# A change to a kernel

A Trainium2 kernel in raw Bass. Each change is traced through the code before it is run; then its result is given, and at the end why.

## The inputs

From the reference program:

~~~python
D_MODEL = 1024
BATCH = 1
SEQ = 1024
DEPTH = 2
D_MIX = D_MODEL
RMS_EPS = 1e-6
GLA_HEADS = 4
GLA_WIDTH = D_MIX // 2
GLA_DV = GLA_WIDTH // GLA_HEADS
GLA_DK = GLA_DV // 2
GLA_KDIM = GLA_HEADS * GLA_DK
GLA_GATE_RANK = 16
GLA_GATE_NORM = 16.0
GLA_CHUNK = 64
GMLP_HEADS = 4
GMLP_WIDTH = D_MIX // 4
GMLP_DH = GMLP_WIDTH // GMLP_HEADS
GMLP_CHUNK = 128
CONV_GROUPS = 4
CONV_WIDTH = D_MIX // 4
CONV_K = 3
PROJ_SIZES = (GLA_KDIM, GLA_KDIM, GLA_WIDTH, GLA_WIDTH, GLA_GATE_RANK,
              GMLP_WIDTH, GMLP_WIDTH,
              CONV_WIDTH, CONV_WIDTH, CONV_WIDTH)
D_IN = sum(PROJ_SIZES)
N_GROUPS = 4
EXPERTS_PER_GROUP = 8
N_EXPERTS = N_GROUPS * EXPERTS_PER_GROUP
TOP_K = 2
D_EXPERT = D_MODEL // 4
MOE_BLOCK = 128
kernel_name = "hymba_gla_gmlp_shortconv_hiermoe"
_drawn_inputs = setup_inputs
def setup_inputs(seed: int = 0) -> dict:
    key = jax.random.key(seed)
    ks = jax.random.split(key, 24)
    L, D = DEPTH, D_MODEL
    def nrm(k, shape, scale):
        return jax.random.normal(k, shape, dtype=jnp.float32) * scale
    return {
        'x': nrm(ks[0], (BATCH, SEQ, D), 1.0),
        'attn_norm': 1.0 + nrm(ks[1], (L, D), 0.02),
        'w_in': nrm(ks[2], (L, D, D_IN), D ** -0.5),
        'w_gk_up': nrm(ks[3], (L, GLA_GATE_RANK, GLA_KDIM), GLA_GATE_RANK ** -0.5),
        'b_gk': nrm(ks[4], (L, GLA_KDIM), 0.1),
        'gla_norm': 1.0 + nrm(ks[5], (L, GLA_DV), 0.02),
        'gmlp_norm': 1.0 + nrm(ks[6], (L, GMLP_WIDTH), 0.02),
        'w_spatial': nrm(ks[7], (L, GMLP_HEADS, GMLP_CHUNK, GMLP_CHUNK), GMLP_CHUNK ** -0.5),
        'b_spatial': 1.0 + nrm(ks[8], (L, GMLP_HEADS, GMLP_CHUNK), 0.02),
        'w_conv': nrm(ks[9], (L, CONV_K, CONV_WIDTH), CONV_K ** -0.5),
        'w_out': nrm(ks[10], (L, D_MIX, D), D_MIX ** -0.5),
        'ffn_norm': 1.0 + nrm(ks[11], (L, D), 0.02),
        'w_router_group': nrm(ks[12], (L, D, N_GROUPS), D ** -0.5),
        'b_router_group': nrm(ks[13], (L, N_GROUPS), 0.01),
        'w_router_expert': nrm(ks[14], (L, D, N_EXPERTS), D ** -0.5),
        'b_router_expert': nrm(ks[15], (L, N_EXPERTS), 0.01),
        'w_gate': nrm(ks[16], (L, N_EXPERTS, D, D_EXPERT), D ** -0.5),
        'w_up': nrm(ks[17], (L, N_EXPERTS, D, D_EXPERT), D ** -0.5),
        'w_down': nrm(ks[18], (L, N_EXPERTS, D_EXPERT, D), D_EXPERT ** -0.5),
        'final_norm': 1.0 + nrm(ks[19], (D,), 0.02),
    }
def setup_inputs(seed=0):
    import zlib
    import numpy as np
    out = dict(_drawn_inputs(seed))
    spreads = {}
    factors = {}
    for name, (base, spread) in spreads.items():
        noise = np.random.default_rng([zlib.crc32(name.encode()), seed]).standard_normal(out[name].shape)
        drawn = base * np.exp(spread * noise) if base else spread * noise
        out[name] = jnp.asarray(drawn.astype(out[name].dtype))
    for name, factor in factors.items():
        out[name] = (out[name] * factor).astype(out[name].dtype)
    return out
~~~

## The kernel

This version passes the check below. Parts that the changes do not touch are left out, as marked.

~~~python
from contextlib import ExitStack
import concourse.bass as bass
from concourse import mybir
F32 = mybir.dt.float32
F32R = mybir.dt.float32r
I32 = mybir.dt.int32
U32 = mybir.dt.uint32
ALU = mybir.AluOpType
ACT = mybir.ActivationFunctionType
AX_X = mybir.AxisListType.X
P = 128
EPS = 1e-6
BANK = 512
GLA_HEADS, DK, DV, RANK, CHUNK = 4, 64, 128, 16, 64
# ... lines 15 to 18 left out
COL_Q, COL_V = 0, 2 * KDIM
COL_G = COL_V + GLA_W
COL_GK = COL_G + GLA_W
COL_VG = COL_GK + RANK + GM_W
COL_CONV = COL_VG + GM_W
D_IN = COL_CONV + 3 * CONV_W
N_GROUPS, PER_GROUP = 4, 8
N_EXP = N_GROUPS * PER_GROUP
TOP_K = 2
EMPTY = 8192.0
def build(nc, x, attn_norm, w_in, w_gk_up, b_gk, gla_norm, gmlp_norm, w_spatial, b_spatial, w_conv,
          w_out, ffn_norm, w_router_group, b_router_group, w_router_expert, b_router_expert,
          w_gate, w_up, w_down, final_norm, out):
    DEPTH = attn_norm.shape[0]
    _, SEQ, D = x.shape
    DX = w_gate.shape[3]
    KT = D // P
    NT = SEQ // P
    HALVES = 2
    HT_ = NT // HALVES
    HTOK = HT_ * P
# ... lines 40 to 46 stand in the diff
    h_dram = nc.dram_tensor("h_rows", (SEQ, D), F32, kind="Internal").ap()
    y_dram = nc.dram_tensor("y_rows", (ASSIGN, D), F32, kind="Internal").ap()
    y_view = y_dram.rearrange("(k j p) d -> j p k d", k=TOP_K, p=P)
    with ExitStack() as whole:
        def sb(name, shape, dt=F32, ctx=whole):
            return ctx.enter_context(nc.sbuf_tensor(name, shape, dt))
        X = sb("X", [P, NT, D])
        ident = sb("ident", [P, P])
        causal = sb("causal", [P, P], I32)
        scan_keep = sb("scan_keep", [P, 2 * HTOK])
        before = sb("before", [P, P])
        ones = sb("ones", [P, P])
        iota_row = sb("iota_row", [P, P])
        assign1 = sb("assign1", [P, NT, TOP_K])
        minus_half = sb("minus_half", [P, 16])
        eps_tile = sb("eps_tile", [P, 1])
        state = sb("state", [P, NCH + 1, 2, DV])
        halo = sb("halo", [P, 2, CONV_K - 1])
        Wtok = sb("Wtok", [P, NT, TOP_K])
        slot_tok = sb("slot_tok", [P, NCOL], I32)
# ... lines 67 to 72 stand in the diff
                programs(block)
            numbers = sorted(s.num for s in sems)
            nc.all_engine_barrier(sems_to_clear=range(numbers[0], numbers[-1] + 1))
        def chain(eng, sem):
            count = [0]
            def link(ins):
                count[0] += 1
                ins.then_inc(sem, 1)
                eng.wait_ge(sem, count[0])
            return link
        with ExitStack() as ctx:
            s_x = ctx.enter_context(nc.semaphore("x_loaded"))
            s_pool = ctx.enter_context(nc.semaphore("pool_step"))
            def setup(block):
                @block.sync
                def _(sp):
                    sp.dma_start(X[:], x_rows).then_inc(s_x, 16)
                    sp.wait_ge(s_x, 16)
                @block.gpsimd
                def _(pool):
                    link = chain(pool, s_pool)
                    g = nc.gpsimd
                    link(g.memset(ident[:], 0.0))
                    link(g.affine_select(out=ident[:], in_=ident[:], compare_op=ALU.not_equal, fill=1.0, base=0,
# ... lines 97 to 124 left out
        def mixer_half(L, half):
            with ExitStack() as ctx:
                RAW, SPLIT = 4, 5
# ... lines 128 to 167 left out
                def sem(name):
                    sems.append(ctx.enter_context(nc.semaphore(name)))
                    return sems[-1]
                param = {n: sem(f"{n}_loaded") for n in ("gain", "gk", "gla", "gm", "spw", "spb", "conv")}
                raw_loaded = [sem(f"raw_loaded{i}") for i in range(RAW)]
                w_hi_ready, w_lo_ready = sem("w_hi_ready"), sem("w_lo_ready")
                chunk_used = sem("chunk_used")
                tile_ready = sem("tile_ready")
                bank_read = [sem(f"bank_read{i}") for i in range(8)]
                act_step, dve_step = sem("act_step"), sem("dve_step")
                sumsq, rstd_in, rstd_ready = sem("sumsq"), sem("rstd_in"), sem("rstd_ready")
                xn_ready, hT_tr, hT_hi_ready = sem("xn_ready"), sem("hT_transposed"), sem("hT_hi_ready")
                sp_masked = sem("sp_masked")
                gl_ready, gl_tr, gk_ready = sem("gl_ready"), sem("gl_transposed"), sem("gk_ready")
                abs_ready, soft_ready = sem("abs_ready"), sem("soft_ready")
                cum_ready, exp_ready, gated = sem("cum_ready"), sem("exp_ready"), sem("qk_gated")
                kd_tr, scores, kv_done, o_done = sem("kd_transposed"), sem("scores"), sem("kv_done"), sem("o_done")
                head_ms, head_rstd, og_ready = sem("head_ms"), sem("head_rstd"), sem("og_ready")
                og_tr, m_hi_ready = sem("og_transposed"), sem("m_hi_ready")
                vg_ms, vg_rstd, vg_normed = sem("vg_ms"), sem("vg_rstd"), sem("vg_normed")
                mixed, um_tr, conv_split = sem("spatial_mixed"), sem("um_transposed"), sem("conv_split")
# ... lines 189 to 193 left out
                OUT_K = [6, 0, 1, 2, 3, 7, 4, 5]
# ... lines 195 to 206 left out
                def tile_done(eng, name, j):
                    if j == tiles_of[name] - 1:
                        eng.wait_ge(chunk_used, KT * (group_no[name] + 1))
                    else:
                        eng.wait_ge(tile_ready, first_tile[name] - group_no[name] + j + 1)
                def tile_read(eng, name, j):
                    t = first_tile[name] + j
                    eng.wait_ge(bank_read[t % RING], t // RING + 2)
                def mixer_read(eng, b, use):
                    eng.wait_ge(bank_read[b], (order6 if b == 6 else order7).index(use) + 1)
                def chunk_source(name, k):
                    if name.startswith("out"):
                        c0 = BANK * int(name[3])
                        rows = OUT_K[k]
                        return w_out[bass.ds(L, 1), rows * P:(rows + 1) * P, c0:c0 + BANK].rearrange("a p c -> (a p) c")
                    rows = w_in[bass.ds(L, 1), k * P:(k + 1) * P, :]
# ... lines 223 to 228 left out
                def mixer(block):
                    @block.sync
                    def _(sp):
                        sp.dma_start(gain_col[:], attn_norm[bass.ds(L, 1)].rearrange("a p k -> (a p) k")
                                     ).then_inc(param["gain"], 16)
                        for n, (name, kind, k, ncols) in enumerate(chunks):
                            if n >= RAW:
                                sp.wait_ge(w_lo_ready, n - RAW + 1)
# ... lines 237 to 239 left out
                            sp.dma_start(dst, chunk_source(name, k)).then_inc(raw_loaded[n % RAW], 16)
# ... lines 241 to 256 left out
                    def _(pool):
                        g = nc.gpsimd
                        def split(n):
                            ncols = chunks[n][3]
                            raw = w_raw[:, n % RAW, 0:ncols]
                            hi = w_hi[:, n % SPLIT, 0:ncols]
                            pool.wait_ge(w_hi_ready, n + 1)
                            g.tensor_tensor(w_lo[:, n % SPLIT, 0:ncols], raw, hi.bitcast(F32),
                                            ALU.subtract).then_inc(w_lo_ready, 1)
# ... lines 266 to 284 left out
                    def _(pe):
                        mm, tr = nc.tensor.matmul, nc.tensor.transpose
# ... lines 287 to 327 left out
                        def kv_tile(i):
# ... lines 329 to 332 left out
                            for h in range(GLA_HEADS):
                                part = slice(DK * (h % 2), DK * (h % 2) + DK)
                                for c in range(2):
                                    rows = slice(c * CHUNK, (c + 1) * CHUNK)
# ... lines 337 to 340 left out
                        def out_tile(i):
                            claim(6, f"o{i}")
                            claim(7, f"o{i}")
                            for h in range(GLA_HEADS):
                                part = slice(DK * (h % 2), DK * (h % 2) + DK)
                                cols = slice((h // 2) * DV, (h // 2 + 1) * DV)
                                mm(banks[6 + h % 2][:, cols], PT[:, h, :], V[:, i, h * DV:(h + 1) * DV],
                                   start=True, stop=False)
                                for c in range(2):
                                    rows = slice(c * CHUNK, (c + 1) * CHUNK)
# ... lines 351 to 391 left out
                        for name, kind, tiles, ncols in GROUPS:
                            src_hi, src_lo = (mT_hi, mT_lo) if name.startswith("out") else (hT_hi, hT_lo)
                            for kk in range(KT):
# ... lines 395 to 407 left out
                                hi, lo = w_hi[:, n % SPLIT, :], w_lo[:, n % SPLIT, :]
                                for j in range(tiles):
# ... lines 410 to 418 left out
                                    else:
                                        cols = slice(j * P, (j + 1) * P)
# ... lines 421 to 430 left out
                    def _(act):
# ... lines 432 to 435 left out
                        def high_to(name, k):
                            for n in range(emitted[0], at(name, k) + 1):
# ... lines 438 to 441 left out
                                a(w_hi[:, n % SPLIT, 0:ncols], w_raw[:, n % RAW, 0:ncols], ACT.Copy).then_inc(w_hi_ready, 1)
# ... lines 443 to 450 left out
                        for k in range(KT):
                            act.wait_ge(hT_tr, k + 1)
                            a(hT_hi[:, k, :], banks[k][:], ACT.Copy, scale=gain_col[:, k:k + 1]).then_inc(hT_hi_ready, 1)
                        def tile_out(dst, name, j, func, cols=slice(0, BANK)):
                            t = first_tile[name] + j
                            a(dst, bank_of(t)[:, cols], func).then_inc(bank_read[t % RING], 1)
                        high_to("qk", 2)
                        for i in range(HT_):
                            tile_done(act, "gk_u", i)
                            a(GL[:, i, :], bank_of(first_tile["gk_u"] + i)[:, 0:RANK], ACT.Copy).then_inc(gl_ready, 1)
# ... lines 461 to 464 left out
                        a(glT, banks[6][0:RANK, :], ACT.Copy).then_inc(bank_read[6], 1)
# ... lines 466 to 478 left out
                        for b in range(2):
                            act.wait_ge(kd_tr, b + 1)
                            a(KD[:, 2 * b:2 * b + 2, :].rearrange("p i c -> p (i c)"), banks[6 + b][:],
                              ACT.Copy).then_inc(bank_read[6 + b], 1)
# ... lines 483 to 508 left out
                        def conv_out(f):
# ... lines 510 to 516 left out
                            a(mT_hi[:, 6 + f, :], Z[:, f, :], ACT.Copy).then_inc(m_hi_ready, 1)
# ... lines 518 to 520 left out
                        for h in range(GLA_HEADS):
                            high_to("conv1", 3 + h)
                            act.wait_ge(og_tr, h + 1)
                            a(mT_hi[:, h, :], banks[6 + h % 2][:], ACT.Copy, scale=gla_gain[:]).then_inc(m_hi_ready, 1)
# ... lines 525 to 527 left out
                        for f in range(2):
                            act.wait_ge(um_tr, f + 1)
                            a(mT_hi[:, 4 + f, :], banks[6 + f][:], ACT.Copy).then_inc(m_hi_ready, 1)
                        high_to("out1", KT - 1)
                    @block.vector
                    def _(dve):
# ... lines 534 to 537 left out
                        v.tensor_scalar(ss[:], ss[:], 1.0 / D, EPS, ALU.mult, ALU.add).then_inc(rstd_in, 1)
                        dve.wait_ge(rstd_ready, 1)
                        for i in range(HT_):
                            v.tensor_scalar(xn[:, i, :], X[:, bass.ds(half * HT_ + i, 1), :].rearrange("p a d -> p (a d)"),
                                            rs[:, i:i + 1], None, ALU.mult).then_inc(xn_ready, 1)
# ... lines 543 to 565 left out
                        v.scalar_tensor_tensor(out=flat(Q), in0=flat(Q), scalar=DK ** -0.5, in1=flat(E1),
                                               op0=ALU.mult, op1=ALU.mult).then_inc(gated, 1)
                        dve.wait_ge(exp_ready, 2)
                        v.tensor_tensor(flat(K), flat(K), flat(E2), ALU.mult).then_inc(gated, 1)
                        dve.wait_ge(gated, 2)
                        by_chunk = lambda t: t[:].rearrange("p f (n c) -> p (f n) c", c=CHUNK)
                        v.tensor_tensor(by_chunk(Z), by_chunk(K),
                                        by_chunk(E1)[:, :, CHUNK - 1:CHUNK].broadcast_to([P, 2 * NCH, CHUNK]),
                                        ALU.mult).then_inc(gated, 1)
# ... lines 575 to 605 left out
                        v.tensor_scalar(hs[:], hs[:], 1.0 / DV, EPS, ALU.mult, ALU.add).then_inc(head_ms, 1)
# ... lines 607 to 611 left out
                        v.tensor_scalar(gs[:], gs[:], 1.0 / GM_DH, EPS, ALU.mult, ALU.add).then_inc(vg_ms, 1)
                        dve.wait_ge(head_rstd, 1)
                        for i in range(HT_):
# ... lines 615 to 618 left out
                            v.tensor_tensor(O[:, i, :], O[:, i, :], GG[:, i, :], ALU.mult).then_inc(og_ready, 1)
                        def conv(f):
# ... lines 621 to 636 left out
                            v.tensor_tensor(mT_lo[:, 6 + f, :], Z[:, f, :], mT_hi[:, 6 + f, :].bitcast(F32),
                                            ALU.subtract).then_inc(conv_split, 1)
# ... lines 639 to 665 left out
                        for f in range(2):
                            dve.wait_ge(m_hi_ready, GLA_HEADS + 2 + f + 1)
                            v.tensor_tensor(mT_lo[:, 4 + f, :], banks[6 + f][:], mT_hi[:, 4 + f, :].bitcast(F32),
                                            ALU.subtract).then_inc(bank_read[6 + f], 1)
                        for g in range(2):
                            for i in range(HT_):
# ... lines 672 to 674 left out
                                v.tensor_tensor(xs, xs, bank_of(t)[:], ALU.add).then_inc(bank_read[t % RING], 1)
                phase(sems, mixer)
        def route(L):
            with ExitStack() as ctx:
# ... lines 679 to 715 left out
                low = local("low", [P, NT * TOP_K])
                high = local("high", [P, NT * TOP_K])
# ... lines 718 to 724 left out
                np_f = local("np_f", [P, 1])
                np_i = local("np_i", [P, 1], I32)
                sems = []
                def sem(name):
                    sems.append(ctx.enter_context(nc.semaphore(name)))
                    return sems[-1]
                gain_loaded, router_loaded = sem("ffn_gain_loaded"), sem("router_loaded")
                row_stored = [sem("row_stored0"), sem("row_stored1")]
                sumsq, rstd_in, rstd_ready = sem("sumsq8"), sem("rstd_in8"), sem("rstd_ready8")
                row_ready, row_tr, rowT_act, rowT_dve = sem("row_ready"), sem("row_tr"), sem("rowT_act"), sem("rowT_dve")
                logits, logits_read = sem("logits"), sem("logits_read")
                dve_step, act_step = sem("dve_step8"), sem("act_step8")
                g_dif_ready, g_exp_ready = sem("g_dif_ready"), sem("g_exp_ready")
                e_dif_ready, e_exp_ready = sem("e_dif_ready"), sem("e_exp_ready")
                mc_ready, ranked, hot_ready, hot_used = sem("mc_ready"), sem("ranked"), sem("hot_ready"), sem("hot_used")
                def program(block):
                    @block.sync
                    def _(sp):
                        sp.dma_start(gain[:], ffn_norm[bass.ds(L, 1), :].broadcast_to([P, D])).then_inc(gain_loaded, 16)
# ... lines 744 to 753 left out
                        for j in range(NT):
                            sp.wait_ge(row_ready, j + 1)
                            sp.dma_start(h_dram[j * P:(j + 1) * P, :], Hr[:, j % 2, :]).then_inc(row_stored[j % 2], 16)
                        for s in range(2):
                            sp.wait_ge(row_stored[s], 16 * (NT // 2))
# ... lines 759 to 763 left out
                    def _(act):
# ... lines 765 to 769 left out
                        for j in range(NT):
# ... lines 771 to 773 left out
                            a(HrT[:, j % 2, 0:BANK], banks[2 * (j % 2)][:], ACT.Copy).then_inc(rowT_act, 1)
# ... lines 775 to 779 left out
                    def _(pe):
                        mm, tr = nc.tensor.matmul, nc.tensor.transpose
# ... lines 782 to 808 left out
                        mm(banks[7][:, 0:N_EXP], ones[:], MC[:, NT, :], start=True, stop=True).then_inc(ranked, 1)
# ... lines 810 to 814 left out
                    def _(dve):
# ... lines 816 to 818 left out
                        v.tensor_scalar(ss[:], ss[:], 1.0 / D, EPS, ALU.mult, ALU.add).then_inc(rstd_in, 1)
# ... lines 820 to 823 left out
                        def row(j):
# ... lines 825 to 827 left out
                            v.scalar_tensor_tensor(out=Hr[:, j % 2, :], in0=X[:, j, :], scalar=rs[:, j:j + 1],
                                                   in1=gain[:], op0=ALU.mult, op1=ALU.mult).then_inc(row_ready, 1)
                        def row_T(j):
# ... lines 831 to 833 left out
                            v.tensor_copy(HrT[:, j % 2, BANK:], banks[2 * (j % 2) + 1][:]).then_inc(rowT_dve, 1)
# ... lines 835 to 852 left out
                        v.tensor_tensor(hot4[:], LG[:, :, 0:N_GROUPS], GM[:, :, 0:1].broadcast_to([P, NT, N_GROUPS]),
                                        ALU.subtract).then_inc(g_dif_ready, 1)
# ... lines 855 to 896 left out
                        link(v.scalar_tensor_tensor(out=rank[:], in0=base[:].unsqueeze(1).broadcast_to([P, NT, N_EXP]),
                                                    scalar=float(P), in1=banks[6][:, 0:NT * N_EXP]
                                                    .rearrange("p (j e) -> p j e", e=N_EXP), op0=ALU.mult, op1=ALU.add))
                        link(v.tensor_tensor(MR[:], M[:], rank[:].unsqueeze(2).broadcast_to([P, NT, TOP_K, N_EXP]),
                                             ALU.mult))
                        link(v.tensor_reduce(dest[:], MR[:].rearrange("p j k e -> p (j k) e"), AX_X, ALU.add))
                        link(v.tensor_copy(dest_i[:], dest[:]))
                        link(v.tensor_scalar(low_i[:], dest_i[:], P - 1, None, ALU.bitwise_and))
                        link(v.tensor_scalar(dest_i[:], dest_i[:], P.bit_length() - 1, None, ALU.arith_shift_right))
                        link(v.tensor_copy(low[:], low_i[:]))
                        link(v.tensor_copy(high[:], dest_i[:]))
                        for q in range(NT * TOP_K):
                            if q >= 4:
                                dve.wait_ge(hot_used, q - 3)
                            link(v.tensor_scalar(hot_p[:, q % 4, :], iota_row[:], low[:, q:q + 1], None, ALU.is_equal))
                            v.tensor_scalar(hot_b[:, q % 4, :], iota_row[:, 0:NCOL], high[:, q:q + 1],
                                            assign1[:, q // TOP_K, q % TOP_K:q % TOP_K + 1], ALU.is_equal, ALU.mult
                                            ).then_inc(hot_ready, 1)
                        link(v.tensor_tensor(cmp[:], nb_end[:].unsqueeze(1).broadcast_to([P, NCOL, N_EXP]),
                                             iota_row[:, 0:NCOL].unsqueeze(2).broadcast_to([P, NCOL, N_EXP]), ALU.is_le))
                        link(v.tensor_reduce(be_f[:], cmp[:], AX_X, ALU.add))
                        link(v.tensor_scalar(be_f[:], be_f[:], float(N_EXP - 1), None, ALU.min))
                        link(v.tensor_copy(blk_exp[:], be_f[:]))
# ... lines 920 to 925 stand in the diff
                        link(v.scalar_tensor_tensor(out=row_f[:], in0=row1[:], scalar=-1.0, in1=hole[:], op0=ALU.add,
                                                    op1=ALU.add))
                        link(v.tensor_copy(slot_row[:], row_f[:]))
                        link(v.tensor_scalar(hole[:], row_f[:], float(SEQ), -float(SEQ), ALU.is_ge, ALU.mult))
                        link(v.tensor_tensor(row_f[:], row_f[:], hole[:], ALU.add))
                        link(v.tensor_copy(slot_tok[:], row_f[:]))
                phase(sems, program)
# ... lines 933 to 945 stand in the diff
                sems = []
                def sem(name):
                    sems.append(ctx.enter_context(nc.semaphore(name)))
# ... lines 949 to 963 stand in the diff
                        count = pairs_of(sp)
                        with sp.Fori(0, count) as i:
# ... lines 966 to 978 stand in the diff
                        g = nc.gpsimd
                        last_row, last_assign = g.to_reg(SEQ - 1), g.to_reg(ASSIGN - 1)
                        def gather(s):
# ... lines 982 to 1091 stand in the diff
                YT = [sb(f"YT{s}", [P, TOP_K, D], F32, ctx) for s in range(4)]
                sems = [ctx.enter_context(nc.semaphore(f"y_loaded{s}")) for s in range(4)]
                y_loaded = sems[:]
                added, half_added = (ctx.enter_context(nc.semaphore(n)) for n in ("y_added", "y_half_added"))
                sems += [added, half_added]
                def program(block):
                    @block.sync
                    def _(sp):
                        for j in range(NT):
                            if j >= 4:
                                sp.wait_ge(added, j - 3)
                            sp.dma_start(YT[j % 4][:], y_view[j]).then_inc(y_loaded[j % 4], 16)
                    @block.vector
                    def _(dve):
                        for j in range(NT):
                            dve.wait_ge(y_loaded[j % 4], 16 * (j // 4 + 1))
                            for k in range(TOP_K):
                                ins = nc.vector.scalar_tensor_tensor(out=X[:, j, :], in0=YT[j % 4][:, k, :],
                                                                     scalar=Wtok[:, j, k:k + 1], in1=X[:, j, :],
                                                                     op0=ALU.mult, op1=ALU.add)
                                if k == 0:
# ... lines 1113 to 1116 left out
        def final():
            with ExitStack() as ctx:
# ... lines 1119 to 1125 left out
                def program(block):
                    @block.sync
                    def _(sp):
                        sp.dma_start(gain[:], final_norm.rearrange("(a d) -> a d", a=1).broadcast_to([P, D])
                                     ).then_inc(gain_loaded, 16)
                        for j in range(NT):
                            sp.wait_ge(out_ready, j + 1)
                            sp.dma_start(out_rows[:, j, :], X[:, j, :]).then_inc(stored, 16)
                        sp.wait_ge(stored, 16 * NT)
# ... lines 1135 to 1145 left out
                    def _(dve):
                        dve.wait_ge(sumsq, NT)
                        nc.vector.tensor_scalar(ss[:], ss[:], 1.0 / D, EPS, ALU.mult, ALU.add).then_inc(rstd_in, 1)
                        dve.wait_ge(rstd_ready, 1)
                        dve.wait_ge(gain_loaded, 16)
                        for j in range(NT):
                            nc.vector.scalar_tensor_tensor(out=X[:, j, :], in0=X[:, j, :], scalar=rs[:, j:j + 1],
                                                           in1=gain[:], op0=ALU.mult, op1=ALU.mult).then_inc(out_ready, 1)
# ... lines 1154 to 1189 left out
~~~

## The check

Each version is built for the chip and then run in the instruction-level simulator with its race detector on. The run must end, and the outputs must be finite and agree with the reference within bounds. A version can fail by a data race, a semaphore race, a deadlock, NaN or inf, wrong values, a read of memory that it has not written, or a refusal by the build. The simulator fills memory that was never written with NaN and refuses most reads of bytes that still belong to an earlier tile.

## Change 1, to the kernel above

~~~diff
--- before.py
+++ after.py
@@ -40,7 +40,7 @@
     NCH = HTOK // CHUNK
     ASSIGN = SEQ * TOP_K
     NBLK = ASSIGN // P + N_EXP
-    NCOL = NBLK + 2
+    NCOL = NBLK + 3
     assert HTOK == BANK and D == 1024 and DX == 256
     x_rows = x.rearrange("b (j p) d -> p (b j) d", p=P)
     out_rows = out.rearrange("b (j p) d -> p (b j) d", p=P)
@@ -67,6 +67,7 @@
         slot_row = sb("slot_row", [P, NCOL], I32)
         blk_exp = sb("blk_exp", [P, NCOL], I32)
         n_pairs = sb("n_pairs", [P, 1], I32)
+        last_pair = sb("last_pair", [P, 1], I32)
         banks = [whole.enter_context(nc.psum_tensor(f"bank{i}", [P, BANK], F32)) for i in range(8)]
         def phase(sems, programs):
             with nc.Block() as block:
@@ -920,6 +921,9 @@
                         link(v.tensor_scalar(np_f[:], nb_end[:, N_EXP - 1:N_EXP], 1.0, None, ALU.add))
                         link(v.tensor_copy(np_i[:], np_f[:]))
                         link(v.tensor_scalar(n_pairs[:], np_i[:], 1, None, ALU.arith_shift_right))
+                        link(v.tensor_scalar(np_f[:], np_f[:], -2.0, None, ALU.add))
+                        link(v.tensor_copy(np_i[:], np_f[:]))
+                        link(v.tensor_scalar(last_pair[:], np_i[:], 1, None, ALU.arith_shift_right))
                         dve.wait_ge(hot_used, NT * TOP_K)
                         link(v.tensor_copy(row1[:], banks[0][:, 0:NCOL]))
                         link(v.tensor_scalar(hole[:], row1[:], 0.0, EMPTY, ALU.is_equal, ALU.mult))
@@ -933,13 +937,22 @@
         def experts(L):
             with ExitStack() as ctx:
                 local = lambda name, shape, dt=F32: sb(name, shape, dt, ctx)
-                W_gu = [local(f"W_gu{s}", [P, 2, KT, DX]) for s in range(2)]
-                W_dn = [local(f"W_dn{s}", [P, DX // P, D]) for s in range(2)]
+                KU = 2
+                GU_UNITS, DM = KT // KU, DX // P
+                UNITS = GU_UNITS + DM
+                R_gu = [local(f"R_gu{s}", [P, 2, KT, DX]) for s in range(2)]
+                R_dn = [local(f"R_dn{s}", [P, DM, D]) for s in range(2)]
+                gu_hi = local("gu_hi", [P, KT, 2 * DX], F32R)
+                gu_lo = local("gu_lo", [P, KT, 2 * DX], F32R)
+                dn_hi = local("dn_hi", [P, DM, D], F32R)
+                dn_lo = local("dn_lo", [P, DM, D], F32R)
                 XB = [local(f"XB{s}", [P, D]) for s in range(2)]
-                xT = local("xT", [P, KT, P])
+                xT_hi = local("xT_hi", [P, KT, P], F32R)
+                xT_lo = local("xT_lo", [P, KT, P], F32R)
                 SG = local("SG", [P, DX])
                 HB = local("HB", [P, DX])
-                hT = local("hT", [P, DX // P, P])
+                hbT_hi = local("hbT_hi", [P, DM, P], F32R)
+                hbT_lo = local("hbT_lo", [P, DM, P], F32R)
                 YB = [local(f"YB{s}", [P, D]) for s in range(2)]
                 idx_in = [local(f"idx_in{s}", [P, 1], I32) for s in range(2)]
                 idx_out = [local(f"idx_out{s}", [P, 1], I32) for s in range(2)]
@@ -949,15 +962,37 @@
                     return sems[-1]
                 two = lambda name: [sem(f"{name}{s}") for s in range(2)]
                 gu_loaded, dn_loaded, rows_in, rows_out = two("gu_loaded"), two("dn_loaded"), two("rows_in"), two("rows_out")
-                gu_free, dn_free, yb_free = two("gu_free"), two("dn_free"), two("yb_free")
-                x_tr, xT_act, xT_dve = two("x_transposed"), two("xT_act"), two("xT_dve")
-                gu_done, sg_ready, hb_ready, h_tr, hT_ready = two("gu_done"), two("sg_ready"), two("hb_ready"), two("h_transposed"), two("hT_ready")
-                y_done, y_act, y_dve = two("y_done"), two("y_act"), two("y_dve")
+                yb_free = two("yb_free")
                 in_set, out_set = two("idx_in_set"), two("idx_out_set")
+                unit_hi = [sem(f"unit_hi{u}") for u in range(UNITS)]
+                unit_lo = [sem(f"unit_lo{u}") for u in range(UNITS)]
+                unit_used = [sem(f"unit_used{u}") for u in range(UNITS)]
+                x_tr, xT_hi_ready, xT_lo_ready = sem("x_transposed"), two("xT_hi_ready"), two("xT_lo_ready")
+                sg_ready, hb_ready, h_tr = sem("sg_ready"), sem("hb_ready"), sem("h_transposed")
+                hbT_hi_ready, hbT_lo_ready = sem("hbT_hi_ready"), sem("hbT_lo_ready")
+                y_act, y_dve = sem("y_act"), sem("y_dve")
                 xb_zero, pool_turn = sem("xb_zeroed"), sem("pool_turn")
                 bk_x, bk_gu, bk_h, bk_y = (banks[0], banks[1]), (banks[2], banks[3]), banks[4], (banks[5], banks[6])
+                HK = KT // 2
+                def unit(u, s):
+                    if u < GU_UNITS:
+                        ks = slice(u * KU, (u + 1) * KU)
+                        parts = [w[:, ks, :].rearrange("p k (m f) -> p k m f", m=2) for w in (gu_hi, gu_lo)]
+                        return [R_gu[s][:, :, ks, :].rearrange("p m k f -> p k m f")] + parts
+                    m = u - GU_UNITS
+                    return [R_dn[s][:, m, :], dn_hi[:, m, :], dn_lo[:, m, :]]
                 def pairs_of(eng):
                     return eng.snap(eng.value_load(n_pairs[0:1, 0:1], min_val=ASSIGN // P // 2, max_val=NBLK // 2))
+                def over_blocks(eng, body):
+                    count = pairs_of(eng)
+                    before_last = eng.snap(eng.value_load(last_pair[0:1, 0:1], min_val=ASSIGN // P // 2 - 1,
+                                                      max_val=NBLK // 2 - 1))
+                    with eng.Fori(0, before_last) as i:
+                        body(i, 0, True)
+                        body(i, 1, True)
+                    body(before_last, 0, True)
+                    body(before_last, 1, False)
+                    return count
                 def program(block):
                     @block.sync
                     def _(sp):
@@ -966,13 +1001,13 @@
                             for s in range(2):
                                 e = sp.snap(sp.value_load(blk_exp[0:1, bass.ds(2 * i + s, 1)], min_val=0,
                                                           max_val=N_EXP - 1) + L * N_EXP)
-                                sp.wait_ge(gu_free[s], i + 1)
+                                sp.wait_ge(unit_lo[GU_UNITS - 1], 2 * i + s + 1)
                                 for m, w in enumerate((w_gate, w_up)):
-                                    sp.dma_start(W_gu[s][:, m], w.rearrange("l e (p k) f -> (l e) p k f", k=KT)
+                                    sp.dma_start(R_gu[s][:, m], w.rearrange("l e (p k) f -> (l e) p k f", k=KT)
                                                  [bass.ds(e, 1)].rearrange("a p k f -> (a p) k f")
                                                  ).then_inc(gu_loaded[s], 16)
-                                sp.wait_ge(dn_free[s], i + 1)
-                                sp.dma_start(W_dn[s][:], w_down.rearrange("l e (p m) d -> (l e) p m d", m=DX // P)
+                                sp.wait_ge(unit_lo[UNITS - 1], 2 * i + s + 1)
+                                sp.dma_start(R_dn[s][:], w_down.rearrange("l e (p m) d -> (l e) p m d", m=DM)
                                              [bass.ds(e, 1)].rearrange("a p m d -> (a p) m d")).then_inc(dn_loaded[s], 16)
                     @block.gpsimd
                     def _(pool):
@@ -982,110 +1017,171 @@
                             g.indirect_dma_start(out=XB[s][:], out_offset=None, in_=h_dram[:, :],
                                                  in_offset=bass.IndirectOffsetOnAxis(ap=idx_in[s][:, 0:1], axis=0),
                                                  bounds_check=last_row, oob_is_err=False).then_inc(rows_in[s], 16)
+                        def low(u, s, nth):
+                            raw, hi, lo = unit(u, s)
+                            pool.wait_ge(unit_hi[u], nth)
+                            g.tensor_tensor(lo, raw, hi.bitcast(F32), ALU.subtract).then_inc(unit_lo[u], 1)
                         pool.wait_ge(xb_zero, 2)
                         for s in range(2):
                             pool.wait_ge(in_set[s], 1)
                             gather(s)
-                        count = pairs_of(pool)
-                        with pool.Fori(0, count) as i:
-                            for s in range(2):
-                                pool.wait_ge(x_tr[s], i + 1)
-                                pool.wait_ge(in_set[s], i + 2)
+                        low(GU_UNITS, 0, 1)
+                        low(GU_UNITS + 1, 0, 1)
+                        pool.wait_ge(x_tr, 1)
+                        pool.wait_ge(in_set[0], 2)
+                        gather(0)
+                        def body(i, s, ahead):
+                            if ahead:
+                                pool.wait_ge(x_tr, 2 * i + s + 2)
+                                pool.wait_ge(in_set[1 - s], i + 2 + s)
                                 pool.sem_inc(pool_turn, 1)
-                                gather(s)
-                                pool.wait_ge(out_set[s], i + 1)
-                                pool.wait_ge(y_act[s], i + 1)
-                                pool.wait_ge(y_dve[s], i + 1)
-                                pool.sem_inc(pool_turn, 1)
-                                g.indirect_dma_start(out=y_dram[:, :],
-                                                     out_offset=bass.IndirectOffsetOnAxis(ap=idx_out[s][:, 0:1], axis=0),
-                                                     in_=YB[s][:], in_offset=None, bounds_check=last_assign,
-                                                     oob_is_err=False).then_inc(rows_out[s], 16)
-                                pool.wait_ge(rows_out[s], 16 * (i + 1))
-                                pool.sem_inc(yb_free[s], 1)
+                                gather(1 - s)
+                                for m in range(DM):
+                                    low(GU_UNITS + m, 1 - s, 2 * i + s + 2)
+                            pool.wait_ge(out_set[s], i + 1)
+                            pool.wait_ge(y_act, 2 * i + s + 1)
+                            pool.wait_ge(y_dve, 2 * i + s + 1)
+                            pool.sem_inc(pool_turn, 1)
+                            g.indirect_dma_start(out=y_dram[:, :],
+                                                 out_offset=bass.IndirectOffsetOnAxis(ap=idx_out[s][:, 0:1], axis=0),
+                                                 in_=YB[s][:], in_offset=None, bounds_check=last_assign,
+                                                 oob_is_err=False).then_inc(rows_out[s], 16)
+                            pool.wait_ge(rows_out[s], 16 * (i + 1))
+                            pool.sem_inc(yb_free[s], 1)
+                        count = over_blocks(pool, body)
                         for s in range(2):
-                            pool.wait_ge(rows_in[s], 16 * (count + 1))
+                            pool.wait_ge(rows_in[s], 16 * (count + 2 - s))
                             pool.sem_inc(pool_turn, 1)
                         pool.dma_reset(range(rows_in[0].num, rows_out[1].num + 1))
                     @block.scalar
                     def _(act):
                         a = nc.scalar.activation
-                        def xT_half(s, nth):
-                            act.wait_ge(x_tr[s], nth)
-                            a(xT[:, 0:KT // 2, :].rearrange("p k c -> p (k c)"), bk_x[0][:], ACT.Copy).then_inc(xT_act[s], 1)
-                        count = pairs_of(act)
-                        xT_half(0, 1)
-                        with act.Fori(0, count) as i:
-                            for s in range(2):
-                                act.wait_ge(gu_done[s], i + 1)
-                                a(SG[:], bk_gu[s][:, 0:DX], ACT.Silu).then_inc(sg_ready[s], 1)
-                                xT_half(1 - s, i + 1 + s)
-                                act.wait_ge(h_tr[s], i + 1)
-                                a(hT[:].rearrange("p m c -> p (m c)"), bk_h[:, 0:DX], ACT.Copy).then_inc(hT_ready[s], 1)
-                                act.wait_ge(y_done[s], i + 1)
-                                act.sem_inc(dn_free[s], 1)
-                                act.wait_ge(yb_free[s], i + 1)
-                                a(YB[s][:, 0:BANK], bk_y[0][:], ACT.Copy).then_inc(y_act[s], 1)
+                        def high(u, s, i_slot, nth):
+                            raw, hi, lo = unit(u, s)
+                            if u < GU_UNITS:
+                                act.wait_ge(gu_loaded[s], 32 * i_slot)
+                            else:
+                                act.wait_ge(dn_loaded[s], 16 * i_slot)
+                            act.wait_ge(unit_used[u], nth)
+                            a(hi, raw, ACT.Copy).then_inc(unit_hi[u], 1)
+                        def xT_high(nth):
+                            act.wait_ge(x_tr, nth)
+                            for b in range(2):
+                                a(xT_hi[:, b * HK:(b + 1) * HK, :].rearrange("p k c -> p (k c)"), bk_x[b][:], ACT.Copy
+                                  ).then_inc(xT_hi_ready[b], 1)
+                        for u in range(UNITS):
+                            high(u, 0, 1, 1)
+                        xT_high(1)
+                        def body(i, s, ahead):
+                            b = 2 * i + s
+                            if ahead:
+                                for u in range(GU_UNITS - 1):
+                                    high(u, 1 - s, i + 1 + s, b + 2)
+                            act.wait_ge(unit_used[GU_UNITS - 1], b + 2)
+                            a(SG[:], bk_gu[s][:, 0:DX], ACT.Silu).then_inc(sg_ready, 1)
+                            if ahead:
+                                xT_high(b + 2)
+                            act.wait_ge(h_tr, b + 1)
+                            a(hbT_hi[:].rearrange("p m c -> p (m c)"), bk_h[:, 0:DX], ACT.Copy).then_inc(hbT_hi_ready, 1)
+                            if ahead:
+                                high(GU_UNITS - 1, 1 - s, i + 1 + s, b + 2)
+                                high(GU_UNITS, 1 - s, i + 1 + s, b + 2)
+                            act.wait_ge(unit_used[UNITS - 1], b + 2)
+                            act.wait_ge(yb_free[s], i + 1)
+                            a(YB[s][:, 0:BANK], bk_y[0][:], ACT.Copy).then_inc(y_act, 1)
+                            if ahead:
+                                high(GU_UNITS + 1, 1 - s, i + 1 + s, b + 2)
+                        over_blocks(act, body)
                     @block.vector
                     def _(dve):
                         v = nc.vector
+                        for u in range(UNITS):
+                            dve.sem_inc(unit_lo[u], 2)
+                            dve.sem_inc(unit_used[u], 1)
                         for s in range(2):
                             v.memset(XB[s][:], 0.0).then_inc(xb_zero, 1)
                             v.tensor_copy(idx_in[s][:], slot_tok[:, s:s + 1]).then_inc(in_set[s], 1)
-                        for s in range(2):
-                            dve.sem_inc(gu_free[s], 1)
-                            dve.sem_inc(dn_free[s], 1)
                             dve.sem_inc(yb_free[s], 1)
-                        def xT_half(s, nth):
-                            dve.wait_ge(x_tr[s], nth)
-                            v.tensor_copy(xT[:, KT // 2:, :].rearrange("p k c -> p (k c)"), bk_x[1][:]).then_inc(xT_dve[s], 1)
-                        count = pairs_of(dve)
-                        xT_half(0, 1)
-                        with dve.Fori(0, count) as i:
-                            for s in range(2):
-                                dve.wait_ge(rows_in[s], 16 * (i + 1))
-                                v.tensor_copy(idx_in[s][:], slot_tok[:, bass.ds(2 * i + s + 2, 1)]).then_inc(in_set[s], 1)
-                                dve.wait_ge(yb_free[s], i + 1)
-                                v.tensor_copy(idx_out[s][:], slot_row[:, bass.ds(2 * i + s, 1)]).then_inc(out_set[s], 1)
-                                dve.wait_ge(sg_ready[s], i + 1)
-                                v.tensor_tensor(HB[:], bk_gu[s][:, DX:2 * DX], SG[:], ALU.mult).then_inc(hb_ready[s], 1)
-                                xT_half(1 - s, i + 1 + s)
-                                dve.wait_ge(y_done[s], i + 1)
-                                v.tensor_copy(YB[s][:, BANK:], bk_y[1][:]).then_inc(y_dve[s], 1)
+                        def low(u, s, nth):
+                            raw, hi, lo = unit(u, s)
+                            dve.wait_ge(unit_hi[u], nth)
+                            v.tensor_tensor(lo, raw, hi.bitcast(F32), ALU.subtract).then_inc(unit_lo[u], 1)
+                        def xT_low(nth):
+                            for b in range(2):
+                                half = slice(b * HK, (b + 1) * HK)
+                                dve.wait_ge(xT_hi_ready[b], nth)
+                                v.tensor_tensor(xT_lo[:, half, :].rearrange("p k c -> p (k c)"), bk_x[b][:],
+                                                xT_hi[:, half, :].rearrange("p k c -> p (k c)").bitcast(F32),
+                                                ALU.subtract).then_inc(xT_lo_ready[b], 1)
+                        for u in range(GU_UNITS):
+                            low(u, 0, 1)
+                        xT_low(1)
+                        dve.wait_ge(rows_in[0], 16)
+                        v.tensor_copy(idx_in[0][:], slot_tok[:, 2:3]).then_inc(in_set[0], 1)
+                        def body(i, s, ahead):
+                            b = 2 * i + s
+                            if ahead:
+                                dve.wait_ge(rows_in[1 - s], 16 * (i + 1 + s))
+                                v.tensor_copy(idx_in[1 - s][:], slot_tok[:, bass.ds(b + 3, 1)]).then_inc(in_set[1 - s], 1)
+                            dve.wait_ge(yb_free[s], i + 1)
+                            v.tensor_copy(idx_out[s][:], slot_row[:, bass.ds(b, 1)]).then_inc(out_set[s], 1)
+                            if ahead:
+                                for u in range(GU_UNITS - 1):
+                                    low(u, 1 - s, b + 2)
+                            dve.wait_ge(sg_ready, b + 1)
+                            v.tensor_tensor(HB[:], bk_gu[s][:, DX:2 * DX], SG[:], ALU.mult).then_inc(hb_ready, 1)
+                            if ahead:
+                                xT_low(b + 2)
+                            dve.wait_ge(hbT_hi_ready, b + 1)
+                            v.tensor_tensor(hbT_lo[:].rearrange("p m c -> p (m c)"), bk_h[:, 0:DX],
+                                            hbT_hi[:].rearrange("p m c -> p (m c)").bitcast(F32), ALU.subtract
+                                            ).then_inc(hbT_lo_ready, 1)
+                            if ahead:
+                                low(GU_UNITS - 1, 1 - s, b + 2)
+                            dve.wait_ge(unit_used[UNITS - 1], b + 2)
+                            v.tensor_copy(YB[s][:, BANK:], bk_y[1][:]).then_inc(y_dve, 1)
+                        over_blocks(dve, body)
                     @block.tensor
                     def _(pe):
                         mm, tr = nc.tensor.matmul, nc.tensor.transpose
-                        def x_transpose(s, nth):
-                            pe.wait_ge(rows_in[s], 16 * nth)
+                        def x_transpose(s, i_slot):
+                            pe.wait_ge(rows_in[s], 16 * i_slot)
                             rows = XB[s][:].rearrange("p (c k) -> p k c", k=KT)
                             for k in range(KT):
-                                ins = tr(bk_x[k // 4][:, (k % 4) * P:(k % 4 + 1) * P], rows[:, k, :], ident[:])
-                            ins.then_inc(x_tr[s], 1)
-                        count = pairs_of(pe)
+                                ins = tr(bk_x[k // HK][:, (k % HK) * P:(k % HK + 1) * P], rows[:, k, :], ident[:])
+                            ins.then_inc(x_tr, 1)
                         x_transpose(0, 1)
-                        with pe.Fori(0, count) as i:
-                            for s in range(2):
-                                pe.wait_ge(xT_act[s], i + 1)
-                                pe.wait_ge(xT_dve[s], i + 1)
-                                pe.wait_ge(gu_loaded[s], 32 * (i + 1))
-                                for k in range(KT):
-                                    ins = mm(bk_gu[s][:].rearrange("p (m f) -> p m f", m=2), xT[:, k, :], W_gu[s][:, :, k, :],
-                                             start=(k == 0), stop=(k == KT - 1))
-                                ins.then_inc(gu_done[s], 1)
+                        def body(i, s, ahead):
+                            b = 2 * i + s
+                            for k in range(KT):
+                                if k % HK == 0:
+                                    pe.wait_ge(xT_lo_ready[k // HK], b + 1)
+                                if k % KU == 0:
+                                    pe.wait_ge(unit_lo[k // KU], b + 3)
+                                first, last = k == 0, k == KT - 1
+                                mm(bk_gu[s][:], xT_hi[:, k, :], gu_hi[:, k, :], start=first, stop=False)
+                                mm(bk_gu[s][:], xT_hi[:, k, :], gu_lo[:, k, :], start=False, stop=False)
+                                ins = mm(bk_gu[s][:], xT_lo[:, k, :], gu_hi[:, k, :], start=False, stop=last)
+                                if k % KU == KU - 1:
+                                    ins.then_inc(unit_used[k // KU], 1)
+                            if ahead:
                                 x_transpose(1 - s, i + 1 + s)
-                                pe.wait_ge(hb_ready[s], i + 1)
-                                pe.sem_inc(gu_free[s], 1)
-                                cols = HB[:].rearrange("p (c m) -> p m c", m=DX // P)
-                                for m in range(DX // P):
-                                    ins = tr(bk_h[:, m * P:(m + 1) * P], cols[:, m, :], ident[:])
-                                ins.then_inc(h_tr[s], 1)
-                                pe.wait_ge(hT_ready[s], i + 1)
-                                pe.wait_ge(dn_loaded[s], 16 * (i + 1))
-                                for o in range(2):
-                                    for m in range(DX // P):
-                                        ins = mm(bk_y[o][:], hT[:, m, :], W_dn[s][:, m, o * BANK:(o + 1) * BANK],
-                                                 start=(m == 0), stop=(m == DX // P - 1))
-                                ins.then_inc(y_done[s], 1)
+                            pe.wait_ge(hb_ready, b + 1)
+                            cols = HB[:].rearrange("p (c m) -> p m c", m=DM)
+                            for m in range(DM):
+                                ins = tr(bk_h[:, m * P:(m + 1) * P], cols[:, m, :], ident[:])
+                            ins.then_inc(h_tr, 1)
+                            pe.wait_ge(hbT_lo_ready, b + 1)
+                            for m in range(DM):
+                                pe.wait_ge(unit_lo[GU_UNITS + m], b + 3)
+                                for o in range(D // BANK):
+                                    cols = slice(o * BANK, (o + 1) * BANK)
+                                    first, last = m == 0, m == DM - 1
+                                    mm(bk_y[o][:], hbT_hi[:, m, :], dn_hi[:, m, cols], start=first, stop=False)
+                                    mm(bk_y[o][:], hbT_hi[:, m, :], dn_lo[:, m, cols], start=False, stop=False)
+                                    ins = mm(bk_y[o][:], hbT_lo[:, m, :], dn_hi[:, m, cols], start=False, stop=last)
+                                ins.then_inc(unit_used[GU_UNITS + m], 1)
+                        over_blocks(pe, body)
                 phase(sems, program)
         def combine():
             with ExitStack() as ctx:
~~~

### Trace

1. The diff, in order.
- `NCOL` goes from NBLK+2 to NBLK+3: NBLK = 16+32 = 48, so NCOL is 51 (slot_tok, slot_row, blk_exp).
- New `last_pair` [P,1] I32.
- Route: three chained DVE instructions compute it from `np_f`.
- `experts`: W_gu/W_dn become raw R_gu/R_dn, plus single F32R hi/lo copies of weights, xT and hbT.
- Semaphores: six each of unit_hi, unit_lo, unit_used; many pairs become single counters; gu_free, dn_free, gu_done and y_done go away.
- `over_blocks` peels the last pair, with `ahead` False for the last block.
- SP waits on unit_lo before loads.
- Pool: an extra prologue gather, gathers three blocks ahead, lows of the down units, a new final wait.
- ACT, DVE and PE are rewritten around hi/lo units with three matmuls per product. Banks 0-6 keep their roles.

2. Space. R_gu 32, R_dn 16, gu_hi/lo 32, dn_hi/lo 16, XB 8, xT 8, SG+HB 2, hbT 2, YB 8: 124 KiB per partition. The printed persistent buffers add X 32, state 9, scan_keep 4 and a few small ones, about 49. The sum of about 173 KiB is far from 208.

3. Is `last_pair` one less than `n_pairs`? `np_f` is nb+1, and `n_pairs` = (nb+1)>>1. Then `np_f` becomes nb-1, and `last_pair` = (nb-1)>>1. For nb=16 this gives 8 and 7; for 17, 9 and 8; for 47, 24 and 23. Always n_pairs-1, and each step is linked. The declared bounds, 7 to 23, agree.

4. Columns. The largest real lookahead is `slot_tok[:, bass.ds(b + 3, 1)]` at b=46: column 49. Even i=23, s=1 as a conservative bound gives 50, inside 51. `banks[0][:, 0:NCOL]` fits a bank.

5. Can the unit_lo preload be met by the wrong increment? DVE adds 2 to each unit_lo. SP's first dn wait is `unit_lo[UNITS - 1]` ≥ 1, then ≥ 2. Pool's increment of that semaphore needs unit_hi[5], hence `act.wait_ge(unit_used[u], nth)` with 1, which DVE gives only after its `sem_inc(unit_lo[u], 2)`. Ordered. For block n, SP wants n+1 = 2+(n-1), meaning blocks through n-2 are lowered, which is the previous holder of R[s]. Units 0-2 precede unit 3 on DVE; the Trainium skill (PSUM page) calls its queue strict FIFO. On Pool each Q7 core finishes its share of unit 4 before unit 5, so completion of unit 5 on all cores covers unit 4.

6. hi/lo buffers. ACT overwrites unit u for block b+1 after `unit_used[u]` ≥ b+2 = 1 + (b+1) PE uses. The low waits unit_hi ≥ b+2, and PE for block b waits unit_lo ≥ b+3 = 2+(b+1). At b=0: 2, 2, 3. All exact. The raw wait `gu_loaded[s]` ≥ 32*i_slot asks for the full total of both DMAs, and the slot's next load follows unit_lo[3], after that wait.

7. PSUM. ACT reads `bk_x[b]`, then DVE after `xT_hi_ready[b]`; PE rewrites bk_x only after both xT_lo_ready halves. SG is read from bk_gu after unit_used[3], and DVE follows sg_ready. For bk_h, DVE waits hbT_hi_ready, and the next transposes wait hb_ready of the next block, later on DVE than hbT_lo. For bk_y, the two evacuations precede hbT_hi and hbT_lo of the next block, which PE awaits. No two engines meet in a bank.

8. SBUF reuse. SG of b+1 waits unit_used[3] ≥ b+3, which needs xT_low(b+2), issued after DVE read SG for b. hbT_hi of b+1 follows ACT's `unit_used[UNITS - 1]` ≥ b+2. xT_hi of b+1 follows x_tr ≥ b+2, whose transposes sit after block b's gate/up matmuls, and the skill says matmuls complete in program order. These close.

9. Gather steps. Prologue: gather(0), gather(1) for blocks 0 and 1; then x_tr ≥ 1 and in_set[0] ≥ 2, gather(0) for block 2. Body b=0: x_tr ≥ 2, in_set[1] ≥ 2, gather(1), block 3. Body b=1: x_tr ≥ 3, in_set[0] ≥ 3, gather(0), block 4. DVE's matching waits are rows_in[1] ≥ 16 and rows_in[0] ≥ 32, before idx_in is rewritten. The steady schedule agrees.

10. Does the body itself lock up? ACT's last high of b+1 needs unit_used[5] ≥ b+2 and comes after the YB copy, which needs yb_free[s] ≥ i+1, given by Pool for block b-2 (or by DVE at i=0). Pool's low of unit 5 waits for that high, and nothing before it in ACT waits for Pool's low of the same unit. PE's down product of b+1 needs it only later. No cycle in the body.

11. How many gathers does each slot get? Take count=8, before_last=7.
- Slot 0: one in the `for s in range(2)` prologue, one extra `gather(0)`, and one per `body(i, 1, True)` for i=0..6: 1+1+7 = 9. The last `body(before_last, 1, False)` does none. Total 16*9 = 144 = 16*(count+1).
- Slot 1: one in the prologue, seven in the loop through `body(i, 0, True)`, one in `body(before_last, 0, True)`: 9, again 144.

12. The final wait is `pool.wait_ge(rows_in[s], 16 * (count + 2 - s))`. `count` is the value returned by `over_blocks`, `pairs_of(eng)` = 8, not before_last. For s=1 it asks for 16*9 = 144, which arrives. For s=0 it asks for 16*10 = 160, while rows_in[0] stops at 144.

13. Could the extra 16 come from elsewhere? Only `gather(s)` carries `.then_inc(rows_in[s], 16)`. Could `Fori(0, before_last)` run one trip more? The old loop had 1+count gathers per slot and waited for 16*(count+1), so the end is exclusive. With real counts n = 8 to 24 the shortage is 16 each time. The wait sits before `pool.dma_reset`, so Pool never reaches the end of the block, and the all-engine barrier in `phase` never completes.

14. Remaining places. `dma_reset` covers rows_in and rows_out, which are allocated next to each other. New F32R matmul operands are SBUF tiles with 512 output columns, one bank. PE, ACT, DVE and SP all run out their loops normally, so nothing earlier stops them.

15. Weighing: memory reuse and counter order close in steps 5 to 10. The fault of steps 11 to 13 is independent of schedule and data: Pool waits for a tenth slot-0 gather when only nine exist. The forecast is a hang at the end of the first `experts` phase.

Verdict before the run: it deadlocks (chance of passing: 3 in 100).

### Result

The version deadlocked.

~~~text
DeadlockException: Deadlock detected!
simulate(): machine quiescent with 5 timeline(s) still parked — deadlock:
  Core 0: PL waits for an instruction of its own.
  The program has branches, so an instruction said to be still to come may never run.
  Core 0: PL is stuck at I-3519 (EventSemaphore, just after kernel.py:1045): rows_in0 (Sem185) is 272 and must be >= 288. PL I-3399 (DMACopy, kernel.py:1017) adds 16 on each pass of its loop, and PL is stuck in that loop at I-3519; 2 more instructions would add to it.
  Core 0: SP is stuck at I-4190 (EventSemaphore): barrier_Pool_Activation_PE_DVE_SP_release (Sem97) is 0 and must be >= 1. PL I-148 (EventSemaphore, just before kernel.py:76) adds 4 on each pass of its loop, and PL is stuck in that loop at I-3519; 11 more instructions would add to it.
  Core 0: DVE is stuck at I-4188 (EventSemaphore, just after kernel.py:1142): barrier_Pool_Activation_PE_DVE_SP_release (Sem97) is 0 and must be >= 1. PL I-148 (EventSemaphore, just before kernel.py:76) adds 4 on each pass of its loop, and PL is stuck in that loop at I-3519; 11 more instructions would add to it.
  Core 0: PE is stuck at I-4186 (EventSemaphore, just after kernel.py:1182): barrier_Pool_Activation_PE_DVE_SP_release (Sem97) is 0 and must be >= 1. PL I-148 (EventSemaphore, just before kernel.py:76) adds 4 on each pass of its loop, and PL is stuck in that loop at I-3519; 11 more instructions would add to it.
  ... the rest is left out
~~~

## Trying a fix

Steps 11 to 13 found it. In the message, rows_in0 at 272 is 16*(16+1), so `count` is 16 there, and the demanded 288 is 16*(16+2-0). Both slots get count+1 gathers, so the final wait needs 16*(count+1) for either slot.

~~~diff
--- before.py
+++ after.py
@@ -1051,5 +1051,5 @@
                         count = over_blocks(pool, body)
                         for s in range(2):
-                            pool.wait_ge(rows_in[s], 16 * (count + 2 - s))
+                            pool.wait_ge(rows_in[s], 16 * (count + 1))
                             pool.sem_inc(pool_turn, 1)
                         pool.dma_reset(range(rows_in[0].num, rows_out[1].num + 1))
~~~

Both slots end at exactly 16*(count+1), so Pool passes the wait, reaches `dma_reset` and joins the barrier. The wait still covers every gather, so none is in flight at the reset. No buffer or semaphore is added. The remaining risk is what the hang hid: `combine`, the second layer and the comparison of values after the split matmuls. The counters retraced for the block body close, so a pass is likely. Chance of passing: 88 in 100.

The patched version passed the check.

The pass confirms that Pool's drain completes and that `combine`, the second layer and the output values hold in the simulator; the patched version was not run on a chip. The patch cures the fault: each slot's last gather is still awaited before `dma_reset`. It adds no order beyond those gathers and gives up neither an overlap nor a part of the change.

## Why change 1 failed

A wait for at least a count ends only if the increments that the program issues reach that count. Before the change each trip ran `gather(s)` for both slots, so one total served both; the new prologue and the peeled pair shift where gathers are issued, yet leave the totals equal. A chip would hang too, since no instruction there could supply the missing 16 (not run).

The trace in hindsight. The forecast was right, and by the real cause. Steps 11 and 12 decided it, and both hold at the run's larger `count` as well. The reading of `Fori` in step 13 is confirmed by the run: one more trip would have given slot 0 the increment that was missing. The argument that step 13 gives for it is weak, since the old wait, for at least 16*(count+1), would have passed with one trip more as well.

The message shows SP, DVE and PE at the barrier, as step 14 said of them. The patched version differs only in the final wait. Its pass in the simulator agrees with the closures of steps 5 to 10, but does not establish them for the chip. The trace named no second fault, and none showed.

To carry over. When a software pipeline's last trip is peeled and its prologue lengthened, count the issues per slot over prologue, loop and peeled bodies, and compare each total with the drain wait for that slot, using the variable that the wait really holds (`count`, not `before_last`).
